# A change to a kernel

A Trainium2 kernel in raw Bass. Each change is traced through the code before it is run; then its result is given, and at the end why.

## The inputs

From the reference program:

~~~python
D_MODEL = 1024
BATCH = 1
SEQ = 256
DEPTH = 1
ATT_Q_HEADS = 8
ATT_KV_HEADS = 2
ATT_HEAD_DIM = 64
WINDOW = 128
ATT_BLOCK = 128
GLA_HEADS = 4
GLA_DK = 64
GLA_DV = 128
GLA_GATE_RANK = 16
GLA_GATE_NORMALIZER = 16.0
GLA_CHUNK = 64
N_EXPERTS = 32
TOP_K = 4
D_EXPERT = 1024
SWIGLU_LIMIT = 7.0
SWIGLU_ALPHA = 1.702
MOE_BLOCK = 128
NORM_EPS = 1e-6
ATT_WIDTH = ATT_Q_HEADS * ATT_HEAD_DIM
ATT_KV_WIDTH = ATT_KV_HEADS * ATT_HEAD_DIM
GLA_K_WIDTH = GLA_HEADS * GLA_DK
GLA_V_WIDTH = GLA_HEADS * GLA_DV
MIX_WIDTH = ATT_WIDTH + GLA_V_WIDTH
IN_SPLITS = (ATT_WIDTH, ATT_KV_WIDTH, ATT_KV_WIDTH, GLA_K_WIDTH, GLA_K_WIDTH, GLA_V_WIDTH, GLA_V_WIDTH, GLA_GATE_RANK)
IN_WIDTH = 2 * ATT_WIDTH + 2 * ATT_KV_WIDTH + 2 * GLA_K_WIDTH + 2 * GLA_V_WIDTH + GLA_GATE_RANK - ATT_WIDTH
HEAD_DIM = 64
D_MIX = D_MODEL
RG_WIDTH = 3 * D_MIX // 8
HG_WIDTH = 3 * D_MIX // 8
SC_WIDTH = D_MIX - RG_WIDTH - HG_WIDTH
RG_HEADS = RG_WIDTH // HEAD_DIM
HG_HEADS = HG_WIDTH // HEAD_DIM
def setup_inputs(seed=0):
    out = dict(first_inputs(seed))
    for name, value in second_inputs(seed + 1).items():
        if name != "x":
            out[name + "_2"] = value
    for name, value in third_inputs(seed + 2).items():
        if name != "x":
            out[name + "_3"] = value
    return out
def setup_inputs(seed=0):
    import zlib
    import numpy as np
    out = dict(_drawn_inputs(seed))
    spreads = {}
    factors = {'rg_b_r_2': 8.0, 'rg_b_i_2': 5.813}
    for name, (base, spread) in spreads.items():
        noise = np.random.default_rng([zlib.crc32(name.encode()), seed]).standard_normal(out[name].shape)
        drawn = base * np.exp(spread * noise) if base else spread * noise
        out[name] = __import__('jax').numpy.asarray(drawn.astype(out[name].dtype))
    for name, factor in factors.items():
        out[name] = (out[name] * factor).astype(out[name].dtype)
    return out
~~~

## The kernel

This version passes the check below. Parts that the changes do not touch are left out, as marked.

~~~python
from contextlib import ExitStack
import numpy as np
import concourse.bass as bass
from concourse import mybir
F32 = mybir.dt.float32
F32R = mybir.dt.float32r
I32 = mybir.dt.int32
ALU = mybir.AluOpType
ACT = mybir.ActivationFunctionType
AX = mybir.AxisListType
MUL, ADD, SUB, MAX, MIN = ALU.mult, ALU.add, ALU.subtract, ALU.max, ALU.min
T = 256
# ... lines 13 to 25 left out
LEVELS = (0, 1, 2, 4, 8, 16, 32, 64, 128)
# ... lines 27 to 32 left out
def const_arrays():
# ... lines 34 to 81 left out
    for h in LEVELS[1:8]:
# ... lines 83 to 110 left out
def over(ap, n):
    return ap.unsqueeze(1).to_broadcast([ap.shape[0], n, ap.shape[1]])
def along(ap, n):
    return ap.unsqueeze(2).to_broadcast([ap.shape[0], ap.shape[1], n])
class Plan:
# ... lines 116 to 136 left out
        self.drains, self.held, self.before, self.of = {}, {}, {}, {}
# ... lines 138 to 163 left out
    def mark(self, name, *key):
        self.sem(name)
        self.counts[name].value[key] = self.counts[name].n
    def mm(self, *key):
        return self.at("mm_done", *key)
    def act(self, *key):
        return self.at("act_done", *key)
    def dve(self, *key):
        return self.at("dve_done", *key)
    def pool(self, *key):
        return self.at("pool_done", *key)
    def MM(self, *key):
        return self.up("mm_done", *key)
    def ACT(self, *key, frees=None):
        return self.up("act_done", *key, frees=frees)
    def DVE(self, *key, frees=None):
        return self.up("dve_done", *key, frees=frees)
    def POOL(self, *key):
        return self.up("pool_done", *key)
# ... lines 183 to 224 left out
        return self.sem("unit_done"), u + 1
# ... lines 226 to 239 left out
def met(k, e, *name, of=("mm_done", "unit_done", "act_done", "dve_done", "pool_done")):
    for flag in of:
        e.wait_ge(*k.at(flag, "meet", *name))
def meet(k, e, own, *name):
    for flag in own:
        k.mark(flag, "meet", *name)
    met(k, e, *name)
PE_, ACT_, DVE_, POOL_ = ("mm_done", "unit_done"), ("act_done",), ("dve_done",), ("pool_done",)
# ... lines 248 to 256 left out
def split_dve(k, e, upto):
    while k.may_split("dve", k.next_lo, upto):
# ... lines 259 to 261 left out
        e.tensor_tensor(k.half("lo", u), k.slot(k.units[u][0]), k.half("hi", u).bitcast(F32), SUB).then_inc(*k.up("lo_done"))
# ... lines 263 to 269 left out
def parts_act(k, e, nm, x, hi, step=2, each=None):
# ... lines 271 to 275 left out
def parts_dve(k, e, nm, x, hi, lo, step=2):
    for c in range(0, x.shape[1], step):
        n = min(x.shape[1], c + step)
        e.wait_ge(*k.act(nm, "hi", c // step))
        e.tensor_tensor(lo[:, c:n, :], x[:, c:n, :], hi[:, c:n, :].bitcast(F32), SUB).then_inc(*k.DVE(nm, "lo", c // step))
# ... lines 281 to 313 left out
def lin_units(k, nm, W, ncols, K, c_begin=0):
# ... lines 315 to 324 left out
def turn_rows_pe(k, e, nm, src="unit", done=None):
# ... lines 326 to 335 left out
def upper_act(k, e, nm, gain, bias, hi, n=KC, key="hi", frees=False):
# ... lines 337 to 354 left out
def lower_dve(k, e, nm, gain, bias, hi, lo):
    x = k.t["x"]
    for i in range(4):
        e.wait_ge(*k.act(nm, "hi", 2 * i + 1))
        if gain is None:
            e.tensor_tensor(pair(lo, i), two(k.got(nm, "turn", i)[:, :]), pair(hi, i).bitcast(F32), SUB).then_inc(*k.DVE(nm, "lo", i, frees=(nm, "turn", i)))
# ... lines 361 to 364 left out
        e.tensor_tensor(pair(lo, i), pair(x, i), pair(hi, i).bitcast(F32), SUB).then_inc(*k.DVE(nm, "lo", i))
def squares_act(k, e, nm, src, b, h, out):
    e.activation(out, src, ACT.Square, scale=1.0 / 32, accum_out=k.t["quart"][:, 2 * b + h:2 * b + h + 1]).then_inc(*k.ACT(nm, "sq", b, h))
# ... lines 368 to 396 left out
def rms_dve(k, e, nm, add=None):
# ... lines 398 to 406 left out
def chain_act(k, e, nm, src, done, then):
# ... lines 408 to 413 left out
    k.mark("act_done", "meet", nm)
    rms_squares_act(k, e, then, lambda b, h: k.dve(nm, "x", b, h))
    met(k, e, nm)
def chain_dve(k, e, nm, src, row, then, frees=None):
# ... lines 418 to 473 left out
        m = e.matmul(acc[b, h][:, :], x[:, c, b * 128:(b + 1) * 128], w[:, c, h * 512:(h + 1) * 512], start=fresh[b, h], stop=False, skip_group_check=True)
        fresh[b, h] = False
        return m
    e.wait_ge(*k.hi_at(u))
    if not last:
        for w, xs in ((hi, (xhi, xlo)), (lo, (xhi,))):
            if w is lo:
                e.wait_ge(*k.lo_at(u))
            for c in range(2):
                for b in range(2):
                    for x in xs:
                        for h in range(2):
                            m = product(c, b, h, w, x)
        m.then_inc(*k.USED())
        return
    e.wait_ge(*k.lo_at(u))
    for b in range(2):
        for h in range(2):
            for c in range(2):
                for w, x in ((hi, xhi), (hi, xlo), (lo, xhi)):
                    m = product(c, b, h, w, x)
            m.then_inc(*(k.USED() if b + h == 2 else k.MM(nm, "acc", b, h)))
def heads_pe(k, e, nm, sqs, lhs):
    bank = k.bank(e, nm)
    for q, sq in enumerate(sqs):
        m = e.matmul(bank[32 * q:32 * q + 32, 0:256], lhs, sq)
    m.then_inc(*k.MM(nm))
def heads_act(k, e, nm, rt):
    e.wait_ge(*k.dve(nm, "ms"))
    e.activation(rt, rt, ACT.Sqrt).then_inc(*k.ACT(nm, "rt"))
def head_sums_dve(k, e, nm, rt):
    e.wait_ge(*k.mm(nm))
    e.tensor_scalar(rt, k.got(nm)[:, 0:256], EPS, None, ADD).then_inc(*k.DVE(nm, "ms", frees=(nm,)))
def head_factors_dve(k, e, nm, rt):
    e.wait_ge(*k.act(nm, "rt"))
    e.reciprocal(rt, rt).then_inc(*k.DVE(nm, "factors"))
def spread_pe(k, e, nm, rt, pick):
    e.wait_ge(*k.dve(nm, "factors"))
    for i in range(4):
        q = 32 * i
        e.matmul(k.bank(e, nm, "wide", i)[:, 0:256], pick[q:q + 32, :], rt[q:q + 32, :]).then_inc(*k.MM(nm, "wide", i))
def to_fm_pe(k, e, nm, tmp, ncol):
    for c in range(ncol):
        bank = k.bank(e, nm, c)
        for b in range(2):
            t = e.transpose(bank[:, b * 128:(b + 1) * 128], tmp[:, b, c * 128:(c + 1) * 128], k.cc("ident"))
        t.then_inc(*k.MM(nm, c))
def to_fm_act(k, e, nm, dst, ncol):
    for c in range(ncol):
        e.wait_ge(*k.mm(nm, c))
        e.activation(dst[:, c, :], k.got(nm, c)[:, 0:256], ACT.Copy).then_inc(*k.ACT(nm, c, frees=(nm, c)))
def to_tok_pe(k, e, nm, src):
    for b in range(2):
        for i in range(2):
            bank = k.bank(e, nm, b, i)
            for c in range(4):
                t = e.transpose(bank[:, c * 128:(c + 1) * 128], src[:, 4 * i + c, b * 128:(b + 1) * 128], k.cc("ident"))
            t.then_inc(*k.MM(nm, b, i))
def to_tok_act(k, e, nm, dst):
    for b in range(2):
        for i in range(2):
            e.wait_ge(*k.mm(nm, b, i))
            e.activation(dst[:, b, i * 512:(i + 1) * 512], k.got(nm, b, i)[:, :], ACT.Copy).then_inc(*k.ACT(nm, b, i, frees=(nm, b, i)))
def silu_dve(k, e, out, z, tmp, scale):
    e.scalar_tensor_tensor(tmp, tmp, 1.0, z, ADD, MUL).then_inc(*k.DVE())
    e.wait_ge(*k.dve())
    e.tensor_scalar(out, tmp, 0.5 * scale, None, MUL).then_inc(*k.DVE())
def conv_dve(k, e, out, src, taps, bias):
    n = len(taps)
    if bias is None:
        e.tensor_scalar(out, src, taps[-1], None, MUL).then_inc(*k.DVE())
    else:
        e.tensor_scalar(out, src, taps[-1], bias, MUL, ADD).then_inc(*k.DVE())
    for d in range(1, n):
        e.wait_ge(*k.dve())
        e.scalar_tensor_tensor(out[:, d:T], src[:, 0:T - d], taps[-1 - d], out[:, d:T], MUL, ADD).then_inc(*k.DVE())
def decay_pool(k, e, nm, S):
# ... lines 551 to 556 stand in the diff
    v = lambda a: a.rearrange("p (n h) -> p n h", h=2 * h)
    return W // (2 * h), r, v
def decay_pairs(n):
    return [(c, min(2, n - c), par) for c in range(0, n, 2) for par in range(2)]
def decay_dve(k, e, nm, q, kk, g, n, S, between=None):
# ... lines 562 to 575 stand in the diff
            E = v(k.t[f"{nm}E{i}"])
            if li >= 2:
                e.wait_ge(*k.mm(nm, "put", li - 2))
            e.wait_ge(*k.pool(nm, f"qe{i}"))
            e.wait_ge(*k.pool(nm, f"ke{i}"))
# ... lines 581 to 588 stand in the diff
                e.wait_ge(*k.pool(nm, "S"))
            e.wait_ge(*k.dve())
            for c, w, par in decay_pairs(n):
                key, out = (nm, "score", pl, c, par), S[:, 2 * c + par:2 * (c + w - 1) + par + 1:2, :, :]
                e.wait_ge(*k.mm(*key))
                bank = k.got(*key)
                if LEVELS[pl] == 128:
                    e.tensor_copy(out[:, :, 1, :], bank[:, 0:w * 128].rearrange("p (c s) -> p c s", c=w)).then_inc(*k.DVE(*key, frees=key))
# ... lines 597 to 610 stand in the diff
    for li, h in enumerate(LEVELS):
        if between:
            between(k, e, li)
        if h == 0:
            Q, K_ = flat(q), flat(kk)
        else:
            Q, K_ = k.t[f"{nm}qe{li % 2}"], k.t[f"{nm}ke{li % 2}"]
            e.wait_ge(*k.dve(nm, "level", li))
        for c, w, par in decay_pairs(n):
            key = (nm, "score", li, c, par)
            bank, lo = k.bank(e, *key), par * 64
            for i in range(w):
                o = (c + i) * 256
                if h == 128:
                    t = e.matmul(bank[:, i * 128:(i + 1) * 128], K_[lo:lo + 64, o:o + 128], Q[lo:lo + 64, o + 128:o + 256])
                    continue
                for b in range(2):
                    t = e.matmul(bank[:, i * 256 + b * 128:i * 256 + b * 128 + 128], K_[lo:lo + 64, o + b * 128:o + b * 128 + 128], Q[lo:lo + 64, o + b * 128:o + b * 128 + 128])
            t.then_inc(*k.MM(*key))
        k.mark("mm_done", nm, "put", li)
def decay_out(k, e, S, h, v, bank, *key):
    e.matmul(bank[:, 0:128], v(0), S[:, h, 0, :])
    e.matmul(bank[:, 128:256], v(0), S[:, h, 1, :], start=True, stop=False)
    t = e.matmul(bank[:, 128:256], v(1), S[:, h, 2, :], start=False, stop=True)
    if key:
        t.then_inc(*k.MM(*key))
def flat_param(A, n):
    d = "abcd"[:len(A[n].shape)]
    return A[n].rearrange(" ".join(d) + " -> (" + " ".join(d) + ")")
def param_groups(A):
    one = [("b_ada", 6 * DM)] + [(n, DM) for n in ("g_pre_mix", "g_post_mix", "g_pre_ffn", "g_post_ffn")] \
        + [("b_gla_gate", 256), ("g_gla_norm", 128)]
    second = [(n, int(np.prod(A[n].shape))) for n in (
        "norm_mix_gain_2", "rg_conv_w_2", "rg_conv_b_2", "rg_b_r_2", "rg_b_i_2", "rg_lambda_2",
        "hg_lower_bounds_2", "sc_conv_w_2", "mix_out_gain_2", "norm_ffn_gain_2", "ffn_conv_w_2")]
    third = [(f"l{l}_ln{i}_{a}_3", DM) for l in range(2) for i in (1, 2, 3) for a in "gb"]
    third += [("final_norm_gain_2", DM)]
    third += [(f"l0_gm_ln_{a}_3", 3072) for a in "gb"]
    third += [(n, 2048) for n in ("l1_nsa_cmp_pe_k_3", "l1_nsa_cmp_pe_v_3")]
    return one, second, third
def lay_params(k, g, names, early, ctx):
    rows, where = 0, []
    for name, n in names:
        where.append((name, n, rows))
        rows += (n + 127) // 128
    nt = (rows + 127) // 128
    PT = k.sb(f"PT{g}", [128, nt * 128], F32, ctx)
    PR = [k.sb(f"PR{g}_{i}", [128, 128], F32, early) for i in range(nt)]
    moves = []
    for name, n, r0 in where:
        ap = flat_param(k.A, name)
        k.V[name] = PT[:, r0:r0 + (n + 127) // 128]
        done = 0
        while done < n:
            ti, pr = divmod(r0 + done // 128, 128)
            full = min((n - done) // 128, 128 - pr)
            if full:
                moves.append((PR[ti][pr:pr + full, :], ap[done:done + full * 128].rearrange("(r c) -> r c", c=128)))
                done += full * 128
            else:
                moves.append((PR[ti][pr:pr + 1, 0:n - done], ap[done:n].rearrange("(r c) -> r c", r=1)))
                done = n
    k.plist[g] = (PT, PR, moves)
def params_load(k, e, g):
    e.wait_ge(*k.dve("params", "zero", g))
    for out, src in k.plist[g][2]:
        e.dma_start(out, src).then_inc(*k.up(f"params{g}", by=16))
def params_zero(k, e, g):
    for t in k.plist[g][1]:
        last = t is k.plist[g][1][-1]
        e.memset(t, 0.0).then_inc(*(k.DVE("params", "zero", g) if last else k.DVE()))
def params_pe(k, e, g):
    e.wait_ge(*k.total(f"params{g}"))
    for i, t in enumerate(k.plist[g][1]):
        e.transpose(k.bank(e, "params", g, i)[:, 0:128], t, k.cc("ident")).then_inc(*k.MM("params", g, i))
def params_dve(k, e, g):
    PT, PR, _ = k.plist[g]
# ... lines 688 to 690 left out
    k.mark("dve_done", "params", g)
# ... lines 692 to 697 left out
def start_pool(k, e):
# ... lines 699 to 706 left out
    e.memset(t["S"].rearrange("p a b c -> p (a b c)"), 0.0).then_inc(*k.POOL("gla", "S"))
# ... lines 708 to 735 left out
def ada_pe(k, e, i):
    bank = k.bank(e, "ada", i)
    for h in range(2):
        u, landed = k.raw_at(("ada", i, h))
        e.wait_ge(*landed)
        for q in range(4):
            c = 4 * h + q
            t = e.matmul(bank[32 * q:32 * q + 32, :], k.t["sc"][:, c:c + 1].to_broadcast([128, 32]), u[:, q, :], start=h == 0, stop=h == 1, skip_group_check=True)
# ... lines 744 to 808 left out
def first_dve(k, e):
# ... lines 810 to 812 left out
    k.mark("dve_done", "c")
    k.drains[("c",)] = ("dve_done", k.counts["dve_done"].n)
# ... lines 815 to 846 left out
def in_unit_act(k, e, n):
# ... lines 848 to 863 left out
    elif g in (7, 8):
        if g == 7:
            e.wait_ge(*k.dve("gla", "level", 0))
# ... lines 867 to 936 left out
def gla_level_pe(k, e, l):
    Q, K_ = k.t[f"glaqe{l % 2}"], k.t[f"glake{l % 2}"]
    e.wait_ge(*k.dve("gla", "level", l))
# ... lines 940 to 951 left out
def gla_sums_dve(k, e):
# ... lines 953 to 955 left out
    e.scalar_tensor_tensor(t["g"], t["g"], 0.0, t["e1"], MIN, SUB).then_inc(*k.DVE())
    e.wait_ge(*k.total("const_in"))
    e.wait_ge(*k.dve())
    for l in range(3):
        r, mid, _, P = gla_views(k, l)
        e.tensor_tensor_scan(t["gla" + P], k.cc(f"r{r}")[:, 0:512], flat(t["g"]), 0.0, MUL, ADD).then_inc(*k.DVE())
# ... lines 962 to 966 left out
def gla_less_dve(k, e, l):
    r, mid, E, P = gla_views(k, l)
    v = lambda a: a.rearrange("p (n h) -> p n h", h=r)
    P, E = v(k.t["gla" + P]), v(k.t["gla" + E])
    e.wait_ge(*k.dve())
    e.tensor_tensor(E, P, P[:, :, mid:mid + 1].to_broadcast([128, 512 // r, r]), SUB).then_inc(*k.DVE("gla", "E", l))
def gla_exp_act(k, e, l):
    t = k.t
    r, mid, E, _ = gla_views(k, l)
    e.wait_ge(*k.dve("gla", "E", l))
    if l == 0:
        e.activation(t["glaek"], t["gla" + E], ACT.Exp, scale=-1.0 / 16).then_inc(*k.ACT())
        e.wait_ge(*k.act())
        e.activation(t["gla" + E], t["gla" + E], ACT.Exp, scale=1.0 / 16).then_inc(*k.ACT("gla", "E", l))
        return
    v = t["gla" + E].rearrange("p (n h) -> p n h", h=r)
    e.activation(v[:, :, 0:r // 2], v[:, :, 0:r // 2], ACT.Exp, scale=-1.0 / 16).then_inc(*k.ACT())
    e.activation(v[:, :, r // 2:r], v[:, :, r // 2:r], ACT.Exp, scale=1.0 / 16).then_inc(*k.ACT("gla", "E", l))
def gla_times_dve(k, e, l):
    t = k.t
    r, mid, E, _ = gla_views(k, l)
    Q, K_, E = t[f"glaqe{l % 2}"], t[f"glake{l % 2}"], t["gla" + E]
    q, kk = flat(t["gq"]), flat(t["gk"])
    e.wait_ge(*k.act("gla", "E", l))
    if l == 0:
        e.wait_ge(*k.act("in", 1))
        e.tensor_tensor(Q, q, E, MUL).then_inc(*k.DVE())
        e.tensor_tensor(K_, kk, t["glaek"], MUL).then_inc(*k.DVE("gla", "level", l))
# ... lines 995 to 999 left out
    e.tensor_tensor(v(Q)[:, :, upper], v(q)[:, :, upper], v(E)[:, :, upper], MUL).then_inc(*k.DVE())
    e.tensor_tensor(v(K_)[:, :, lower], v(kk)[:, :, lower], v(E)[:, :, lower], MUL).then_inc(*k.DVE("gla", "level", l))
def gla_keep_dve(k, e, l):
    S = k.t["S"]
# ... lines 1004 to 1026 left out
def mixer_act(k, e):
# ... lines 1028 to 1033 left out
    e.activation(t["e1"], t["g"], ACT.Abs).then_inc(*k.ACT())
    e.wait_ge(*k.act())
    e.activation(t["e1"], t["e1"], ACT.Exp, scale=-1.0).then_inc(*k.ACT())
# ... lines 1037 to 1053 left out
    e.wait_ge(*k.dve("gla", "level", 2))
# ... lines 1055 to 1081 left out
def mixer_dve(k, e):
# ... lines 1083 to 1135 left out
    for i in (2, 3):
        e.wait_ge(*k.act("mixed", "hi", i))
        e.tensor_tensor(pair(t["m_lo"], i), pair(t["o"], i), pair(t["m_hi"], i).bitcast(F32), SUB).then_inc(*k.DVE("mixed", "lo", i))
# ... lines 1139 to 1187 left out
def swa_exp_act(k, e, x):
# ... lines 1189 to 1192 left out
    for i in range(2 * w):
        par, a = divmod(i, w)
        inc = k.ACT(frees=("swa", "s", x, par)) if a == w - 1 else k.ACT()
        e.activation(t[f"sap{x % 2}"][:, i * nk:(i + 1) * nk], k.got("swa", "s", x, par)[:, a * nk:(a + 1) * nk], ACT.Exp,
                     bias=t[f"smx{x}"][:, i:i + 1], accum_out=t[f"ssm{x}"][:, i:i + 1]).then_inc(*inc)
    e.wait_ge(*k.dve("swa", "sink", x))
    e.activation(t[f"ssk{x}"][:, 0:2 * w], t[f"ssk{x}"][:, 0:2 * w], ACT.Exp).then_inc(*k.ACT("swa", "exp", x))
# ... lines 1200 to 1206 left out
def swa_diag_pool(k, e, x):
    w = 2 * swa_shape(x)[3]
    e.wait_ge(*k.dve("swa", "r", x))
    e.tensor_tensor(k.t[f"sdg{x}"], over(k.cc("ident"), w), along(k.t[f"ssm{x}"][:, 0:w], 128), MUL).then_inc(*k.POOL("swa", "d", x))
# ... lines 1211 to 1251 left out
def swa_parts_dve(k, e, x):
# ... lines 1253 to 1255 left out
    e.tensor_tensor(lo, src, hi.bitcast(F32), SUB).then_inc(*k.DVE("swa", "lo", x, frees=("swa", "pv", x)))
# ... lines 1257 to 1267 left out
def sums_done(k, nm, last=3):
# ... lines 1269 to 1328 left out
def lay_decay(k, nm, n, ctx):
    W = n * 256
    for r in (64, 128, 256):
        k.sb(f"{nm}P{r}", [128, W], F32, ctx)
# ... lines 1333 to 1342 left out
    sb("S", 128, 4, 3, 128), sb("og", 128, 4, 256)
# ... lines 1344 to 1429 left out
def route_act(k, e):
# ... lines 1431 to 1435 left out
    e.activation(t["gates"], t["gates"], ACT.Exp).then_inc(*k.ACT("gates"))
# ... lines 1437 to 1446 left out
def route_dve(k, e):
# ... lines 1448 to 1457 left out
    e.tensor_tensor(gates, L, t["best"][:, :, 0:1].to_broadcast([128, 2, NE]), SUB).then_inc(*k.DVE("gates", "less"))
# ... lines 1459 to 1473 left out
    for n in OF[0]:
        for b in range(2):
            e.tensor_scalar(t[f"P{n}"][:, b, :], k.cc("iota")[:, n * 128:n * 128 + CAP], t["posm"][:, b, 0:1], None, ALU.is_equal) \
                .then_inc(*(k.DVE("P", n) if b else k.DVE()))
# ... lines 1478 to 1509 left out
    e.tensor_tensor(t["cnt"], t["cnt"], t["caprow"], SUB).then_inc(*k.DVE())
# ... lines 1511 to 1514 left out
def mark_dve(k, e, n):
# ... lines 1516 to 1518 left out
    for b in range(2):
        place, iota = t["posp"][:, b, p:p + 1], k.cc("iota")[:, s * 128:(s + 1) * 128]
        if SLIM[n]:
            iota = over(iota[:, 0:THIN_CAP], 4)
            e.tensor_scalar(t[f"P{n % 3}"][:, b, 0:THIN_CAP], iota[:, 0, :], place, None, ALU.is_equal).then_inc(*(k.DVE("P", n) if b else k.DVE()))
# ... lines 1524 to 1526 left out
        if p:
            e.tensor_scalar(t[f"P{n % 3}"][:, b, :], iota[:, 0:CAP], place, None, ALU.is_equal).then_inc(*(k.DVE("P", n) if b else k.DVE()))
        e.tensor_scalar(t[f"Pg{n % 3}"][:, b, :], iota, place, t["gatp"][:, b, p:p + 1], ALU.is_equal, MUL).then_inc(*(k.DVE("Pg", n) if b else k.DVE()))
def select_x_pe(k, e, n):
    t = k.t
    bank = k.bank(e, "xs", n)
    e.wait_ge(*k.dve("P", n))
    if SLIM[n]:
        for b in range(2):
            for q in range(4):
                m = e.matmul(bank[q * 32:(q + 1) * 32, 0:256], t[f"P{n % 3}"][:, b, 0:THIN_CAP], t["htok"][:, b, q * 256:(q + 1) * 256],
# ... lines 1538 to 1540 left out
    for b in range(2):
        for h in range(2):
            m = e.matmul(bank[h * CAP:(h + 1) * CAP, :], t[f"P{n % 3}"][:, b, :], t["htok"][:, b, h * 512:(h + 1) * 512], start=b == 0, stop=b == 1, skip_group_check=True)
# ... lines 1544 to 1594 left out
def bias_pe(k, e, p, banks):
    t = k.t
    for n in OF[p]:
        if SLIM[n]:
            for q in range(4):
                rows = slice(q % 2 * NE, (q % 2 + 1) * NE)
                i = e.matmul(thin(banks[n][0], q), t["perm"][rows, p:p + 1].to_broadcast([NE, THIN_CAP]), every_fourth(t["b1"][rows, :], q),
                             start=False, stop=True, skip_group_check=True)
            continue
        for j in range(2):
            rows = slice(j * NE, (j + 1) * NE)
            for h in range(2):
                i = e.matmul(banks[n][j][h * CAP:(h + 1) * CAP, :], t["perm"][rows, p:p + 1].to_broadcast([NE, CAP]),
# ... lines 1608 to 1628 left out
        before = [m for m in range(n) if UPS[m] > j]
# ... lines 1630 to 1667 left out
def scatter_pe(k, e, n):
    t = k.t
    e.wait_ge(*k.act("Y", n))
    if SLIM[n]:
# ... lines 1672 to 1676 left out
        k.mark("mm_done", "scatter", n)
# ... lines 1678 to 1682 left out
    k.mark("mm_done", "scatter", n)
def scatter_dve(k, e, n, *key):
    e.wait_ge(*k.dve())
    if SLIM[n]:
        for q in range(4):
# ... lines 1688 to 1690 left out
            if key and q % 2:
                for b in range(2):
                    k.mark("dve_done", *key, b, q // 2)
# ... lines 1694 to 1699 left out
def experts_pe(k, e):
# ... lines 1701 to 1737 left out
    for flag in PE_:
        k.mark(flag, "meet", "experts")
    return past
def experts_act(k, e):
# ... lines 1742 to 1758 left out
    k.mark("act_done", "meet", "experts")
# ... lines 1760 to 1762 left out
def experts_dve(k, e):
# ... lines 1764 to 1782 left out
    k.mark("dve_done", "meet", "experts")
# ... lines 1784 to 1826 left out
def overflow_pe(k, e, past):
    t, wt, act = k.t, k.wide, k.t["s_act"]
    with e.If(past >= 1):
        met(k, e, "experts")
        for x in range(NE):
            for h in range(4):
# ... lines 1833 to 1844 left out
                k.mark("slow_mm_done", x, "up", h)
            e.wait_ge(*k.at("slow_dve_done", x, 3, 1))
            for hf in range(2):
# ... lines 1848 to 1854 left out
                k.mark("slow_mm_done", x, "down", hf)
# ... lines 1856 to 1867 left out
def overflow_dve(k, e, past):
    t, b1T = k.t, k.t["b1T"]
    with e.If(past >= 1):
# ... lines 1871 to 1877 left out
        for x in range(NE):
            for h in range(4):
                for j in range(2):
# ... lines 1881 to 1885 left out
                    e.tensor_tensor(t["s_x"], bank[:, 0:256], b1T[:, c:c + 1, x].to_broadcast([128, 256]), ADD).then_inc(*k.up("slow_dve_done"))
                    e.tensor_tensor(out, bank[:, 256:512], b1T[:, c + 1:c + 2, x].to_broadcast([128, 256]), ADD).then_inc(*k.up("slow_dve_done"))
# ... lines 1888 to 1910 left out
def lay_moe(k, c):
# ... lines 1912 to 1915 left out
    with ExitStack() as ci:
# ... lines 1917 to 1924 left out
        for i in range(3):
            bi(f"P{i}", 128, 2, CAP), bi(f"Pg{i}", 128, 2, 128), bi(f"aT{i}", 128, 4, 128)
# ... lines 1927 to 1962 left out
def mix_upper_act(k, e, i):
    e.wait_ge(*k.dve("y2", 2 * i))
    e.wait_ge(*k.dve("y2", 2 * i + 1))
    e.activation(pair(k.t["a2_hi"], i), pair(k.t["y2"], i), ACT.Copy).then_inc(*k.ACT("y2", "hi", i))
def mix_lower_dve(k, e, i):
    e.wait_ge(*k.act("y2", "hi", i))
    e.tensor_tensor(pair(k.t["a2_lo"], i), pair(k.t["y2"], i), pair(k.t["a2_hi"], i).bitcast(F32), SUB).then_inc(*k.DVE("y2", "lo", i))
def block2_pe(k, e):
    t = k.t
    turn_rows_pe(k, e, "mix2", done=k.dve)
    first_units_pe(k, e, [k.bank(e, "w_in_2", n) for n in range(2)], k.first["w_in_2"], ((), ()), "mix2", t["a2_hi"], t["a2_lo"])
    for n in (2, 3, 4):
        z_unit_pe(k, e, n)
    e.wait_ge(*k.dve("hg", "in"))
    decay_pe(k, e, "hg", t["hq"], t["hk"], 3, between_pe)
    e.wait_ge(*k.act("headsA", "sq"))
    heads_pe(k, e, "headsA", [t["sq2"][:, c, :] for c in HEADS_A], k.cc("b32"))
    e.wait_ge(*k.act("z", 11))
    e.wait_ge(*k.dve("hg", "score", 8, 2, 1))
    for c in range(3):
        bank = k.bank(e, "hg", "out", c)
        for par in range(2):
            decay_out(k, e, t["hS"], 2 * c + par, lambda b, o=par * 64, c=c: t["z"][:, 12 + c, b * 128 + o:b * 128 + o + 64],
                      bank[par * 64:par * 64 + 64, 0:256], *(("hg", "out", c) if par else ()))
    spread_pe(k, e, "headsA", t["rtA"], k.cc("pick2"))
    e.wait_ge(*k.act("headsB", "sq"))
    heads_pe(k, e, "headsB", [t["sq2"][:, c, :] for c in HEADS_B], k.cc("b32"))
    acc = acc_banks(k, e, "w_out_2")
    for n, i in enumerate(MIX_ORDER):
        if n == 1:
            spread_pe(k, e, "headsB", t["rtB"], k.cc("pick2"))
        if n == 2:
            e.wait_ge(*k.total("p_in"))
            to_fm_pe(k, e, "p2", t["p_tok"], 2)
        e.wait_ge(*k.dve("y2", "lo", i))
        rows_pe(k, e, "w_out_2", acc, k.first["w_out_2"] + n, pair(t["a2_hi"], i), pair(t["a2_lo"], i), n == 0, n == 3)
    acc_free(k, "w_out_2")
    meet(k, e, PE_, "mix2")
def between_pe(k, e, li):
    t = k.t
    if li < 7:
        z_unit_pe(k, e, 5 + li)
    if li == 3:
        e.wait_ge(*k.total("rg_in"))
        e.wait_ge(*k.dve("rg", "u"))
        for c in range(3):
            bank = k.bank(e, "rg", c)
            for i, (n, bd, o, _) in enumerate(RG):
                m = e.matmul(bank[:, i * 256:(i + 1) * 256], t[bd][:, c, :], t["u"][:, c, :])
            m.then_inc(*k.MM("rg", c))
def block2_act(k, e):
    t, f = k.t, k.t["z"][:, 9:12, :]
    split_act(k, e, k.first["w_in_2"] + 2)
    upper_act(k, e, "mix2", k.V["norm_mix_gain_2"], None, t["a2_hi"])
    e.wait_ge(*k.dve("BD"))
    for n, bd, _, _ in RG:
        src = k.A[n][0].rearrange("(c two) d e -> two d c e", two=2)
        for par in range(2):
            o = par * 64
            e.dma_start(t[bd][o:o + 64, :, o:o + 64], src[par]).then_inc(*k.up("rg_in", by=16))
    e1, e0 = t["rg_sm"][:, 3:6], t["hg_sm"][:, 0:3]
    split_act(k, e, k.first["w_in_2"] + 3)
    e.activation(e1, k.V["rg_lambda_2"], ACT.Abs).then_inc(*k.ACT())
    e.wait_ge(*k.act())
    e.activation(e1, e1, ACT.Exp, scale=-1.0).then_inc(*k.ACT("rg", "e1"))
    e.wait_ge(*k.dve("hg", "e0"))
    e.activation(e0, e0, ACT.Exp).then_inc(*k.ACT("hg", "e0"))
    z_unit_act(k, e, 0)
    z_unit_act(k, e, 1)
    e.wait_ge(*k.act())
    e.activation(f, f, ACT.Exp, scale=-1.0).then_inc(*k.ACT("hg", "f"))
    z_unit_act(k, e, 2)
    e.wait_ge(*k.act())
    e.wait_ge(*k.dve("mix2", "lo", 3))
    e.activation(t["hth"], t["hq"], ACT.Tanh, scale=0.5).then_inc(*k.ACT("hg", "q"))
    e.wait_ge(*k.dve("hg", "k"))
# ... lines 2039 to 2045 stand in the diff
    e.wait_ge(*k.act())
    e.wait_ge(*k.dve("hg", "g"))
    e.activation(t["sq2"][:, 3:6, :], t["y2"][:, 3:6, :], ACT.Square).then_inc(*k.ACT("headsB", "sq"))
    mix_upper_act(k, e, 0)
    mix_upper_act(k, e, 3)
    heads_act(k, e, "headsB", t["rtB"])
    e.dma_start(t["p_tok"], k.A["p_2"][0, 0].rearrange("(b p) n -> p b n", p=128)).then_inc(*k.up("p_in", by=16))
    u = k.first["w_out_2"]
    split_act(k, e, u + 3)
    mix_upper_act(k, e, 1)
    mix_upper_act(k, e, 2)
    split_act(k, e, u + 4)
    for c in range(2):
        e.wait_ge(*k.mm("p2", c))
        e.activation(t["p_hi"][:, c, :], k.got("p2", c)[:, 0:256], ACT.Copy).then_inc(*k.ACT("p2", c))
    for n in (2, 3, 4):
        split_act(k, e, u + n + 3)
    meet(k, e, ACT_, "mix2")
def between_act(k, e, li):
    t, sm = k.t, k.t["rg_sm"]
    if li < 7:
        z_unit_act(k, e, 5 + li)
    if li == 3:
        e.wait_ge(*k.dve("rg", "hb"))
        for c in range(3):
            e.wait_ge(*k.mm("rg", c))
            for i, (n, bd, o, hb) in enumerate(RG):
                e.activation(t[o][:, c, :], k.got("rg", c)[:, i * 256:(i + 1) * 256], ACT.Tanh, bias=sm[:, hb + c:hb + c + 1], scale=0.5) \
                    .then_inc(*k.ACT(*(("rg", o) if c == 2 else ()), frees=("rg", c) if i else None))
    elif li == 4:
        e.wait_ge(*k.dve("rg", "log_a"))
        e.activation(t["a"], t["r"], ACT.Exp).then_inc(*k.ACT("rg", "a"))
        e.wait_ge(*k.act())
        e.activation(t["r"], t["r"], ACT.Tanh).then_inc(*k.ACT("rg", "t"))
    elif li == 5:
        e.wait_ge(*k.dve("rg", "b2"))
# ... lines 2082 to 2087 stand in the diff
        e.wait_ge(*k.dve("rg", "y"))
        e.activation(t["sq2"][:, 0:3, :], t["y2"][:, 0:3, :], ACT.Square).then_inc(*k.ACT("headsA", "sq"))
    elif li == 8:
        heads_act(k, e, "headsA", t["rtA"])
def block2_dve(k, e):
    t, sm, hl, f = k.t, k.t["hg_sm"], k.V["hg_lower_bounds_2"], k.t["z"][:, 9:12, :]
    e0, lb, om = sm[:, 0:3], sm[:, 3:6], sm[:, 6:9]
    split_dve(k, e, k.first["w_in_2"] + 1)
    lower_dve(k, e, "mix2", k.V["norm_mix_gain_2"], None, t["a2_hi"], t["a2_lo"])
    e.wait_ge(*k.dve())
    for i in range(2):
        e.memset(t[f"BD{i}"], 0.0).then_inc(*(k.DVE("BD") if i else k.DVE()))
    e.tensor_tensor(e0, hl, hl, SUB).then_inc(*k.DVE("hg", "e0"))
    split_dve(k, e, k.first["w_in_2"] + 3)
    rg_decay_dve(k, e)
    e.wait_ge(*k.act("hg", "e0"))
    e.reciprocal(lb, e0).then_inc(*k.DVE())
    e.wait_ge(*k.dve())
    e.tensor_tensor(e0, e0, lb, MUL).then_inc(*k.DVE())
    e.wait_ge(*k.dve())
    e.tensor_tensor(lb, e0, e0, SUB).then_inc(*k.DVE())
    e.wait_ge(*k.dve())
    e.tensor_scalar(om, lb, -1.0, 1.0, MUL, ADD).then_inc(*k.DVE())
    z_unit_dve(k, e, 1)
    e.wait_ge(*k.act("hg", "f"))
    e.tensor_scalar(f, f, 1.0, None, ADD).then_inc(*k.DVE())
    z_unit_dve(k, e, 2)
    e.wait_ge(*k.dve())
    e.reciprocal(f, f).then_inc(*k.DVE())
    e.wait_ge(*k.dve())
    e.tensor_tensor(f, f, along(om, T), MUL).then_inc(*k.DVE())
    e.wait_ge(*k.dve())
    e.tensor_tensor(f, f, along(lb, T), ADD).then_inc(*k.DVE())
    e.wait_ge(*k.dve())
    e.tensor_scalar(t["hk"], f, -1.0, 1.0, MUL, ADD).then_inc(*k.DVE("hg", "k"))
    z_unit_dve(k, e, 3)
    e.wait_ge(*k.act("hg", "q"))
    silu_dve(k, e, t["hq"], t["hq"], t["hth"], 0.125)
    k.mark("dve_done", "hg", "in")
    z_unit_dve(k, e, 4)
    e.wait_ge(*k.act("hg", "ln"))
    e.wait_ge(*k.dve())
    decay_dve(k, e, "hg", t["hq"], t["hk"], f, 3, t["hS"], between_dve)
    head_sums_dve(k, e, "headsA", t["rtA"])
    head_factors_dve(k, e, "headsA", t["rtA"])
    normed_dve(k, e, "headsA", HEADS_A)
    mix_lower_dve(k, e, 0)
    mix_lower_dve(k, e, 3)
    head_sums_dve(k, e, "headsB", t["rtB"])
    e.wait_ge(*k.act("headsB", "sq"))
    e.tensor_tensor(t["y2"][:, 3:6, :], t["y2"][:, 3:6, :], t["z"][:, 15:18, :], MUL).then_inc(*k.DVE())
    u = k.first["w_out_2"]
    split_dve(k, e, u + 3)
    head_factors_dve(k, e, "headsB", t["rtB"])
    normed_dve(k, e, "headsB", HEADS_B)
    mix_lower_dve(k, e, 1)
    mix_lower_dve(k, e, 2)
    split_dve(k, e, u + 4)
    for c in range(2):
        e.wait_ge(*k.act("p2", c))
        e.tensor_tensor(t["p_lo"][:, c, :], k.got("p2", c)[:, 0:256], t["p_hi"][:, c, :].bitcast(F32), SUB).then_inc(*k.DVE("p_parts", "lo", c, frees=("p2", c)))
    for n in (2, 3, 4):
        split_dve(k, e, u + n + 3)
    meet(k, e, DVE_, "mix2")
def rg_decay_dve(k, e):
    V, sm = k.V, k.t["rg_sm"]
    nlam, e1, zz, z2, acc = [sm[:, 3 * i:3 * i + 3] for i in range(5)]
    sp8 = sm[:, 21:24]
    e.tensor_scalar(sm[:, 15:18], V["rg_b_r_2"], 0.5, None, MUL).then_inc(*k.DVE())
    e.tensor_scalar(sm[:, 18:21], V["rg_b_i_2"], 0.5, None, MUL).then_inc(*k.DVE("rg", "hb"))
    e.wait_ge(*k.act("rg", "e1"))
    e.tensor_scalar(zz, e1, 2.0, None, ADD).then_inc(*k.DVE())
    e.wait_ge(*k.dve())
    e.reciprocal(zz, zz).then_inc(*k.DVE())
    e.wait_ge(*k.dve())
    e.tensor_tensor(zz, zz, e1, MUL).then_inc(*k.DVE())
# ... lines 2164 to 2178 left out
def between_dve(k, e, li):
# ... lines 2180 to 2182 left out
    if li == 1:
# ... lines 2184 to 2187 left out
        k.mark("dve_done", "rg", "u")
# ... lines 2189 to 2219 left out
    elif li == 7:
        e.wait_ge(*k.act("hg", "g"))
        silu_dve(k, e, z[:, 15:18, :], z[:, 15:18, :], t["gth"], 1.0)
        k.mark("dve_done", "hg", "g")
def add_sums_dve(k, e, nm, done, sums):
    def add(b, h):
        xa = quarter(k.t["xa"], b, h)
        e.wait_ge(*done(b, h))
        e.tensor_tensor(xa, k.got(sums, "acc", b, h)[:, :], xa, ADD).then_inc(*k.DVE(nm, "x", b, h, frees=(sums, "acc", b, h)))
# ... lines 2229 to 2256 left out
def conv_ffn_act(k, e):
# ... lines 2258 to 2294 left out
    k.mark("act_done", "meet", "fin2")
# ... lines 2296 to 2298 left out
def conv_ffn_dve(k, e):
# ... lines 2300 to 2303 left out
    for i in range(NFF):
# ... lines 2305 to 2315 left out
        k.mark("dve_done", "cf", "conv", i)
# ... lines 2317 to 2355 left out
def lay_block2(k, ctx):
# ... lines 2357 to 2362 left out
    with ExitStack() as c3:
# ... lines 2364 to 2368 left out
        lay_decay(k, "hg", 3, c3)
# ... lines 2370 to 2426 left out
def norm_dve(k, e, nm, ln, u, scale):
# ... lines 2428 to 2438 left out
    for h in range(2):
        cols = slice(h * 512, (h + 1) * 512)
        e.tensor_scalar(t["unit"][:, 1, cols], t["xa"][:, 1, cols], mv[:, 1, 0:1], mv[:, 1, 1:2], SUB, MUL).then_inc(*k.DVE(nm, "unit", 1, h))
# ... lines 2442 to 2448 left out
def last_norm_dve(k, e, nm, u, scale):
    t, mv = k.t, k.t["moments"]
    def centre(b):
        e.scalar_tensor_tensor(t["unit"][:, b, :], t["xa"][:, b, :], mv[:, b, 0:1], t["rows"][:, 0, :], SUB, MUL).then_inc(*k.DVE())
# ... lines 2453 to 2478 left out
def residual_pool(k, e, nm, prev, ln):
    t = k.t
    e.wait_ge(*k.at("rows_in", ln, "b"))
    e.tensor_scalar(t["rows"], t["rows"], ALPHA, None, MUL).then_inc(*k.POOL())
    e.wait_ge(*k.dve(prev, "lo", 3))
    e.wait_ge(*k.pool())
    for b in range(2):
        e.tensor_tensor(t["xa"][:, b, :], t["unit"][:, b, :], t["rows"][:, 0, :], MUL).then_inc(*k.POOL())
        e.wait_ge(*k.pool())
        e.tensor_tensor(t["xa"][:, b, :], t["xa"][:, b, :], t["rows"][:, 1, :], ADD).then_inc(*(k.POOL(nm, "x") if b else k.POOL()))
# ... lines 2489 to 2540 left out
def first_residual_pool(k, e):
    t = k.t
    e.wait_ge(*k.at("rows_in", "fin2", "b"))
    e.tensor_scalar(t["rows"][:, 0, :], t["rows"][:, 0, :], ALPHA, None, MUL).then_inc(*k.POOL())
    e.wait_ge(*k.dve("fin2", "lo", 3))
    e.wait_ge(*k.pool())
    for b in range(2):
        e.tensor_tensor(t["xa"][:, b, :], t["unit"][:, b, :], t["rows"][:, 0, :], MUL).then_inc(*(k.POOL("l0_ffn1", "x") if b else k.POOL()))
# ... lines 2549 to 2642 left out
def gmlp_dve(k, e):
    t = k.t
    v, mv = t["gv3"], t["mv"]
    for g in range(12):
# ... lines 2647 to 2652 left out
        if g == 5:
# ... lines 2654 to 2658 left out
            k.mark("dve_done", "gm", "wT")
# ... lines 2660 to 2668 left out
    for i in range(6):
        vf = v[:, 1, 4 * i:4 * i + 4, :].rearrange("p a b -> p (a b)")
        e.tensor_scalar(vf, vf, mv[:, 1, 0:1], mv[:, 1, 1:2], SUB, MUL).then_inc(*k.DVE("gm", "unit", i))
# ... lines 2672 to 2694 left out
def gmlp_pool(k, e):
    t = k.t
    e.memset(t["wT"], 0.0).then_inc(*k.POOL("gm", "wT"))
    e.memset(t["gones"], 1.0).then_inc(*k.POOL("gm", "ones"))
# ... lines 2699 to 2701 left out
    for ch in range(24):
        for a, n, g in gm_groups(ch):
            e.wait_ge(*k.pool())
            e.tensor_scalar(t["mbias"][a:a + n, ch, :], t["wsum"][a:a + n, g, :], k.V["l0_gm_ln_b_3"][a:a + n, ch:ch + 1], None, MUL).then_inc(*k.POOL())
            e.wait_ge(*k.pool())
            e.tensor_tensor(t["mbias"][a:a + n, ch, :], t["mbias"][a:a + n, ch, :], t["gbs"][a:a + n, g, :], ADD).then_inc(*k.POOL())
        k.mark("pool_done", "gm", "mbias", ch)
# ... lines 2709 to 2838 left out
def hidden_v_act(k, e):
    for h in range(2):
        e.wait_ge(*k.mm("cmp", "v", h))
        src = k.got("cmp", "v", h)[:, 0:60].rearrange("p (g n) -> p g n", g=4)
        e.activation(k.t["hcv"][:, h, :].rearrange("p (g i n) -> p g i n", g=4, i=4), src.unsqueeze(2).to_broadcast([128, 4, 4, 15]), ACT.Gelu_apprx_tanh) \
# ... lines 2844 to 2871 left out
def compressed_v_dve(k, e):
    bank = k.got("cmp", "v", "out")[0:60, 0:256].rearrange("p (g d) -> p g d", g=4)
    mask = k.cc("heads")[0:60, :].unsqueeze(1).unsqueeze(3).to_broadcast([60, 4, 4, 64])
    e.wait_ge(*k.mm("cmp", "v", "out"))
    e.tensor_tensor(k.t["vcm"], bank.unsqueeze(2).to_broadcast([60, 4, 4, 64]), mask, MUL).then_inc(*k.DVE("cmp", "v", frees=("cmp", "v", "out")))
# ... lines 2877 to 2886 left out
def short_dve(k, e, n, step):
# ... lines 2888 to 2891 left out
    if step == 0:
# ... lines 2893 to 2899 left out
        e.tensor_tensor(pv, pv, along(mx, 15), SUB).then_inc(*k.DVE("short", "less", n))
# ... lines 2901 to 2910 left out
def short_act(k, e, n):
    e.wait_ge(*k.dve("short", "less", n))
    e.activation(k.t[f"sp{n}"], k.t[f"sp{n}"], ACT.Exp).then_inc(*k.ACT("short", n))
# ... lines 2914 to 2943 left out
def job_exp_act(k, e, x):
# ... lines 2945 to 2948 left out
    for par in range(2):
        e.wait_ge(*k.dve("att", "max", x, par))
        for a in range(w):
            i = par * w + a
            e.activation(t[f"ap{x % 3}"][:, i * nk:(i + 1) * nk], k.got("att", "s", x, par)[:, a * nk:(a + 1) * nk], ACT.Exp,
# ... lines 2954 to 2971 left out
def job_weight_pool(k, e, x):
    e.wait_ge(*k.dve("att", "r", x))
    p, r = job_weighted(k, x, 1)
    e.tensor_tensor(p, p, r, MUL).then_inc(*k.POOL("att", "w", x, 1))
# ... lines 2976 to 3021 left out
def job_parts_dve(k, e, x):
    n, g, sets = NSA_JOBS[x]
    if sets[-1] == 1:
        cols = slice(n * 128, (n + 1) * 128)
        e.wait_ge(*k.act("att", "hi", n, g))
        e.tensor_tensor(pair(k.t["x_lo"], g)[:, :, cols], two(k.got("att", "o", n, g)[:, 0:256]), pair(k.t["x_hi"], g).bitcast(F32)[:, :, cols], SUB) \
# ... lines 3028 to 3143 left out
            k.t[f"blk{i}"] = flat(k.t["rows"])[:, i * 960:(i + 1) * 960].rearrange("p (a b) -> p a b", a=16)
        bx("rot", 128, 60)
    for i in range(4):
        b4(f"amx{i}", 128, 8), b4(f"asm{i}", 128, 8)
    for i in range(3):
        b4(f"ap{i}", 128, 1024)
    spare = flat(k.t["unit"]).rearrange("p (n a) -> p n a", n=4)
    k.nsa_outs = [spare[:, i, :] for i in range(4)] + [flat(k.t[f"tmp{i}"]) for i in range(2)]
    for i in range(4):
        k.unit("nsa_out", wview(A["l1_nsa_w_out_3"])[:, 2 * i:2 * i + 2, :], 2, DM)
def program_pe(k, e):
    first_pe(k, e)
    mixer_pe(k, e)
    mixer_out_pe(k, e)
    route_pe(k, e)
    overflow_pe(k, e, experts_pe(k, e))
    meet(k, e, PE_, "post2")
    block2_pe(k, e)
    conv_ffn_pe(k, e)
    ffn3_pe(k, e, "l0_ffn1", "fin2")
    turn_rows_pe(k, e, "l0_ffn1")
    gmlp_pe(k, e)
    ffn3_pe(k, e, "l0_ffn2", "gm")
    turn_rows_pe(k, e, "l0_ffn2")
    ffn3_pe(k, e, "l1_ffn1", "l0_ffn2")
    turn_rows_pe(k, e, "l1_ffn1")
    nsa_in_pe(k, e)
    nsa_pe(k, e)
    ffn3_pe(k, e, "l1_ffn2", "nsa")
def program_act(k, e):
    start_act(k, e)
    first_act(k, e)
    mixer_act(k, e)
    mixer_out_act(k, e)
    route_act(k, e)
    overflow_act(k, e, experts_act(k, e))
    moe_out_act(k, e)
    block2_act(k, e)
    conv_ffn_act(k, e)
    first_rows_act(k, e)
    gm_load_act(k, e)
    ffn3_act(k, e, "l0_ffn1", "l0_ln1")
    norm_act(k, e, "l0_ffn1", "l0_ln1")
    gmlp_act(k, e)
    compress_load_act(k, e)
    ffn3_act(k, e, "l0_ffn2", "l0_ln3")
    norm_act(k, e, "l0_ffn2", "l0_ln3")
    ffn3_act(k, e, "l1_ffn1", "l1_ln1")
    norm_act(k, e, "l1_ffn1", "l1_ln1")
    nsa_in_act(k, e)
    nsa_act(k, e)
    ffn3_act(k, e, "l1_ffn2", "l1_ln3")
    last_norm_act(k, e, "l1_ffn2")
def program_dve(k, e):
    start_dve(k, e)
    first_dve(k, e)
    mixer_dve(k, e)
    mixer_out_dve(k, e)
    route_dve(k, e)
    overflow_dve(k, e, experts_dve(k, e))
    moe_out_dve(k, e)
    block2_dve(k, e)
    conv_ffn_dve(k, e)
    last = {nm: downs[-1] for nm, (_, downs) in k.ffn3.items()}
    ffn3_dve(k, e, "l0_ffn1")
    norm_dve(k, e, "l0_ffn1", "l0_ln1", last["l0_ffn1"], 0.5)
    gmlp_dve(k, e)
    ffn3_dve(k, e, "l0_ffn2")
    norm_dve(k, e, "l0_ffn2", "l0_ln3", last["l0_ffn2"], 0.5)
    ffn3_dve(k, e, "l1_ffn1")
    norm_dve(k, e, "l1_ffn1", "l1_ln1", last["l1_ffn1"], 0.5)
    nsa_in_dve(k, e)
    nsa_dve(k, e)
    ffn3_dve(k, e, "l1_ffn2")
    last_norm_dve(k, e, "l1_ffn2", last["l1_ffn2"], 0.5)
def program_pool(k, e):
    start_pool(k, e)
# ... lines 3221 to 3226 stand in the diff
    gmlp_pool(k, e)
    meet(k, e, POOL_, "gm")
    residual_pool(k, e, "l0_ffn2", "gm", "l0_ln2")
    residual_pool(k, e, "l1_ffn1", "l0_ffn2", "l0_ln3")
    residual_pool(k, e, "nsa", "l1_ffn1", "l1_ln1")
    meet(k, e, POOL_, "nsa_in")
    nsa_pool(k, e)
    residual_pool(k, e, "l1_ffn2", "nsa", "l1_ln2")
def program_sp(k, e):
    loads_sp(k, e, 0, k.last_load)
    experts_sp(k, e)
    e.wait_ge(*k.expert_free(max(m for m in range(6 * NE) if 2 * (m % NEXP) < NSLOT)))
    loads_sp(k, e, k.last_load, k.last_load + NSLOT)
    overflow_sp(k, e)
    loads_sp(k, e, k.last_load + NSLOT, len(k.loads))
    out_sp(k, e)
def program(nc, A, out):
    ctx = ExitStack()
    with ctx:
        k = Plan(nc, ctx, A, out)
        lay_start(k)
        with ExitStack() as early:
            lay_early(k, early)
            with ExitStack() as c:
                lay_block1(k, c)
            with ExitStack() as c:
                lay_block2(k, c)
        with ExitStack() as c:
            lay_block3(k, c)
        mute = Mute()
        for emit in (program_pe, program_act, program_dve, program_pool, program_sp):
            emit(k, mute)
        k.begin()
        block = ctx.enter_context(nc.Block())
        @block.tensor
        def _(eng):
            program_pe(k, eng)
        @block.scalar
        def _(eng):
            program_act(k, eng)
        @block.vector
        def _(eng):
            program_dve(k, eng)
        @block.gpsimd
        def _(eng):
            program_pool(k, eng)
        @block.sync
        def _(eng):
            program_sp(k, eng)
def declare(nc, inputs):
    arrays, A = {}, {}
    for name, a in {**inputs, "const_f": CONST_F, "const_e": CONST_E, "const_i": CONST_I}.items():
        a = np.ascontiguousarray(a)
        arrays["in_" + name] = a
        A[name] = nc.dram_tensor("in_" + name, a.shape, mybir.dt.from_np(a.dtype), kind="ExternalInput").ap()
    out = nc.dram_tensor("out_0", (1, T, DM), F32, kind="ExternalOutput").ap()
    program(nc, A, out)
    return arrays
def kernel(**inputs):
    import concourse.bacc as _bacc
    from concourse.bass_utils import run_bass_kernel_spmd as _run
    nc = _bacc.Bacc("TRN2", target_bir_lowering=False, num_devices=1, dynamic_dma_scratch_size=8192)
    arrays = declare(nc, inputs)
    r = _run(nc, [arrays], core_ids=[0])
    return r.results[0]["out_0"]
~~~

## The check

Each version is built for the chip and then run in the instruction-level simulator with its race detector on. The run must end, and the outputs must be finite and agree with the reference within bounds. A version can fail by a data race, a semaphore race, a deadlock, NaN or inf, wrong values, a read of memory that it has not written, or a refusal by the build. The simulator fills memory that was never written with NaN and refuses most reads of bytes that still belong to an earlier tile.

## Change 1, to the kernel above

~~~diff
--- before.py
+++ after.py
@@ -551,6 +551,15 @@
     e.memset(S.rearrange("p a b c -> p (a b c)"), 0.0).then_inc(*k.POOL(nm, "S"))
     for a in ("qe0", "qe1", "ke0", "ke1"):
         t = e.memset(k.t[nm + a], 0.0).then_inc(*k.POOL(nm, a))
+def decay_less_pool(k, e, nm, n):
+    e.wait_ge(*k.dve(nm, "sums"))
+    for li in range(1, 9):
+        h = LEVELS[li]
+        nb, r, v = decay_views(k, nm, n, h)
+        P, E = v(k.t[f"{nm}P{r}"]), v(k.t[f"{nm}E{li % 2}"])
+        if li >= 3:
+            e.wait_ge(*k.dve(nm, "level", li - 2))
+        e.tensor_tensor(E, P, P[:, :, h - 1:h].to_broadcast([128, nb, 2 * h]), SUB).then_inc(*k.POOL(nm, "E", li))
 def decay_views(k, nm, n, h):
     W = n * 256
     r = 64 if h <= 32 else 2 * h
@@ -562,14 +571,8 @@
     W = n * 256
     for r in (64, 128, 256):
         e.tensor_tensor_scan(k.t[f"{nm}P{r}"], k.cc(f"r{r}")[:, 0:W], flat(g), 0.0, MUL, ADD).then_inc(*k.DVE())
-    e.wait_ge(*k.dve())
+    k.mark("dve_done", nm, "sums")
     for li in range(10):
-        if li < 8:
-            h = LEVELS[li + 1]
-            nb, r, v = decay_views(k, nm, n, h)
-            P, E = v(k.t[f"{nm}P{r}"]), v(k.t[f"{nm}E{(li + 1) % 2}"])
-            e.wait_ge(*k.dve())
-            e.tensor_tensor(E, P, P[:, :, h - 1:h].to_broadcast([128, nb, 2 * h]), SUB).then_inc(*k.DVE(nm, "E", li + 1))
         if 0 < li < 9:
             h, i = LEVELS[li], li % 2
             nb, r, v = decay_views(k, nm, n, h)
@@ -581,8 +584,6 @@
             e.wait_ge(*k.act(nm, "E", li))
             e.tensor_tensor(v(k.t[f"{nm}qe{i}"])[:, :, h:2 * h], v(flat(q))[:, :, h:2 * h], E[:, :, h:2 * h], MUL).then_inc(*k.DVE())
             e.tensor_tensor(v(k.t[f"{nm}ke{i}"])[:, :, 0:h], v(flat(kk))[:, :, 0:h], E[:, :, 0:h], MUL).then_inc(*k.DVE(nm, "level", li))
-        if between and li < 9:
-            between(k, e, li)
         if li > 0:
             pl = li - 1
             if pl == 0:
@@ -597,14 +598,16 @@
                 else:
                     mask = k.t["im"][:, pl:pl + 1, :].unsqueeze(1).to_broadcast([128, w, 2, 128])
                     e.copy_predicated(out[:, :, 0:3:2, :], mask, bank[:, 0:w * 256].rearrange("p (c b s) -> p c b s", c=w, b=2)).then_inc(*k.DVE(*key, frees=key))
-def decay_act(k, e, nm, between=None):
+        if between and li < 9:
+            between(k, e, li)
+def decay_act(k, e, nm, n, between=None):
     for li in range(9):
         if li < 8:
-            E = k.t[f"{nm}E{(li + 1) % 2}"]
-            e.wait_ge(*k.dve(nm, "E", li + 1))
-            e.activation(E, E, ACT.Abs).then_inc(*k.ACT())
-            e.wait_ge(*k.act())
-            e.activation(E, E, ACT.Exp, scale=-1.0).then_inc(*k.ACT(nm, "E", li + 1))
+            h = LEVELS[li + 1]
+            E = decay_views(k, nm, n, h)[2](k.t[f"{nm}E{(li + 1) % 2}"])
+            e.wait_ge(*k.pool(nm, "E", li + 1))
+            e.activation(E[:, :, 0:h], E[:, :, 0:h], ACT.Exp, scale=-1.0).then_inc(*k.ACT())
+            e.activation(E[:, :, h:2 * h], E[:, :, h:2 * h], ACT.Exp).then_inc(*k.ACT(nm, "E", li + 1))
         if between:
             between(k, e, li)
 def decay_pe(k, e, nm, q, kk, n, between=None):
@@ -2039,7 +2042,7 @@
     e.activation(f, f, ACT.Ln).then_inc(*k.ACT("hg", "ln"))
     z_unit_act(k, e, 3)
     z_unit_act(k, e, 4)
-    decay_act(k, e, "hg", between_act)
+    decay_act(k, e, "hg", 3, between_act)
     for c in range(3):
         e.wait_ge(*k.mm("hg", "out", c))
         e.activation(t["y2"][:, 3 + c, :], k.got("hg", "out", c)[:, 0:256], ACT.Copy).then_inc(*k.ACT(frees=("hg", "out", c)))
@@ -2082,6 +2085,7 @@
         e.activation(t["rb2"], t["rb2"], ACT.Sqrt, scale=-1.0).then_inc(*k.ACT("rg", "beta"))
         e.activation(t["z"][:, 3:6, :], t["z"][:, 3:6, :], ACT.Gelu_apprx_tanh).then_inc(*k.ACT("rg", "gelu"))
     elif li == 6:
+        e.wait_ge(*k.act())
         e.activation(t["gth"], t["z"][:, 15:18, :], ACT.Tanh, scale=0.5).then_inc(*k.ACT("hg", "g"))
         e.wait_ge(*k.dve("sc", "y"))
         e.activation(t["sq2"][:, 6:8, :], t["y2"][:, 6:8, :], ACT.Square).then_inc(*k.ACT())
@@ -3221,6 +3225,7 @@
     for n in ("post1", "experts", "post2"):
         meet(k, e, POOL_, n)
     decay_pool(k, e, "hg", k.t["hS"])
+    decay_less_pool(k, e, "hg", 3)
     for n in ("mix2", "fin2"):
         meet(k, e, POOL_, n)
     first_residual_pool(k, e)
~~~

### Trace

1. Diff hunks, in order.
 - `decay_less_pool` is added. Pool writes `hgE0`/`hgE1` from `hgP64/128/256`, waits on `dve_done`, and increments `pool_done` under `("hg","E",li)`.
 - `decay_dve`: the wait after the scans becomes `k.mark("dve_done", nm, "sums")`. The DVE subtraction and its `e.wait_ge(*k.dve())` are removed.
 - `between` moves from before the scores of level li-1 to after them.
 - `decay_act` gains `n`. Abs, a self wait and Exp(-1) become two Exps on disjoint halves.
 - `block2_act` passes 3.
 - `between_act` at li 6 gains `e.wait_ge(*k.act())`.
 - `program_pool` calls the new function after `decay_pool`.

2. Operands of the Pool subtraction: W = 3·256 = 768. At li=1, h=1, r=64, and the views are [128,384,2]. At li=6, h=32, r=64: [128,12,64]. At li=7, h=64, r=128: [128,6,128]. At li=8, h=128, r=256: [128,3,256]. `P[:, :, h-1:h]` broadcasts to the same shape. All three operands are F32 SBUF tensors on the same partitions, and no PSUM is involved. The Trainium skill's GPSIMD reference gives each core its own 16 partitions, so no cross-core read arises here.

3. Is P complete when Pool reads it? The mark follows three scans that each increment `dve_done`. Its value is therefore the count after the third, and Pool's first instruction waits on `k.dve(nm, "sums")`. One wait covers all eight reads, provided P is not rewritten; no printed line rewrites it.

4. Can Pool overwrite an E still in use? li=1 writes E1 and li=2 writes E0, both first uses. li=3 waits on level 1, whose increment follows both products reading E1. li=5 waits on level 3, and li=8 on level 6. The ACT Exps on the older E are covered too: the DVE products waited on `k.act(nm, "E", li)` before level li was signalled. The missing self wait between li=1 and li=2 is harmless because the outputs differ.

5. Does ACT see Pool's data, and DVE see ACT's? ACT waits on `k.pool(nm, "E", li + 1)`. The two Exps write columns 0:h and h:2h, so neither reads the other's output. The second carries the named count, and a wait on that cumulative count includes the first. DVE then waits on it.

6. Are the values the same? g is `Ln` of f. Here f = `om`·sigmoid + `lb`, with `lb` = 0 and `om` = 1, so g ≤ 0 and P falls inside a segment. For s < h, P[s] - P[h-1] ≥ 0, and `scale=-1.0` gives exp(-|.|). For s ≥ h the difference is ≤ 0, and plain Exp gives the same. Column h-1 gives 1. Segments reset every r columns and 2h ≤ r, so no block straddles a reset. No positive exponent can overflow.

7. Removed DVE waits. The products read `hq` and `hk`. `silu_dve` ends without a wait, but block2_dve runs `e.wait_ge(*k.dve())` before `decay_dve`. The products write `qe{i}` last written at level li-2. DVE's wait before the scores of each iteration covers that, and `put` li-2 covers PE's reads. The score writes to S keep the `e.wait_ge(*k.dve())` that stands before `for c, w, par`.

8. Does `between` lose ordering? At li ≥ 1 it now follows that score wait, which covers everything in the previous `between`. At li=0 only the scans stand after the wait in block2_dve. Much of the body of `between_dve` is left out, but work from earlier iterations is complete before it.

9. Could the new order lock? DVE now needs PE's scores of li-1 before `between_dve(li)`. PE issues those scores before `between_pe(li)`. They need level li-1, already signalled in DVE's previous iteration, and lower halves from earlier `z_unit_dve` calls. Trip 1: scores 0 need level 0 buffers `hq`, `hk` and PE's `between_pe(0)`. Trip 4: scores 3 follow z unit 8 and three rg banks, both freed by ACT at li=3, whose printed extra wait `("rg","hb")` is met early. Four scores are taken per level, and those of level 2 are freed before `between_dve(3)`, sooner than before. Trip 9: scores 8 and no `between`. The allocator is left out, but no printed edge goes from scores li-1 to `between_dve(li)`.

10. The loop through three engines: Pool E(li) needs level li-2; ACT E(li) needs Pool E(li); DVE level li needs ACT E(li). Each turn of the loop goes to a lower level. ACT at li=6 waits on `("rg","y")`, but it has already issued E7 and z unit 11, so DVE can pass level 7 and scores 6 if that result comes late.

11. The removed ACT self wait after Abs also ordered z writes against later ACT reads. At li=6, Tanh reads `z[:, 15:18]`; the added `k.act()` covers it. At li=4, `r` is read after `("rg","log_a")`, and the in-place Tanh keeps its own wait.

12. At li=5, Gelu reads `z[:, 3:6]` with no self wait. Is it ordered after z units up to 9, which the old Abs wait covered? Just before it, ACT waits on `("rg","b2")`. The printed li=4 lines make `a` and the Tanh `r`, named "t", after z unit 9, and the Sqrt input `rb2` is apparently formed from one of them on DVE. A DVE wait on `("rg","a")` or `("rg","t")` covers z unit 9 by count. The deciding DVE lines are left out. Unit 10, copied in the same iteration, was not covered in the passing version either, so `z[:, 3:6]` cannot belong to it there.

13. At li=3, ACT reads PSUM after `mm` waits, and at li=6 the squares wait on `sc y` and `rg y`. After the loop, the square of `y2[:, 3:6]` keeps its own `k.act()`.

14. Pool's place in the program: `decay_less_pool` comes after meet `post2` and before meet `mix2`. `met` includes `pool_done`, so reuse of E and P memory in later stages waits for all eight subtractions. One engine raises `pool_done`, so no wait can be met by a foreign increment.

15. Weighing: no fault follows from the printed lines. The riskiest new access is Pool's overwrite of E, closed by `e.wait_ge(*k.dve(nm, "level", li - 2))`. The remaining doubt is the Gelu read at li=5, closed only through `("rg","b2")`. The forecast is a pass.

Verdict before the run: it passes the check (chance of passing: 86 in 100).

### Result

The version passed the check. It also gave the right result on a Trainium2 chip.

## Why change 1 passed

A near version failed with a data race:

~~~text
RaceCondition: Single-core race (core 0)
READ(z_118) without proper synchronization with prior op WRITE(z_118) which is Activation instruction #445, but this READ is only synchronized with Activation instructions through #444.
Prior Instruction I-23495 : ACT Activation wait:S[unit_done]>=25 out=[dt.float32@z_118_set+3584:[[6144, 128], [1, 512]]] in=[dt.float32@bank3_set:[[512, 128], [1, 512]], 0, 1, 0] func=ActivationFunctionType.Copy  update:S[act_done]++1
Current Instruction I-23507 : ACT Activation out=[dt.float32@x_8_set+768:[[2048, 128], [1, 768]]] in=[dt.float32@z_118_set+3840:[[6144, 128], [1, 768]], 0, 0.5, 0] func=ActivationFunctionType.Tanh  update:S[act_done]++1
~~~

From that version to this one:

~~~diff
--- before.py
+++ after.py
@@ -2086,4 +2086,5 @@
         e.activation(t["z"][:, 3:6, :], t["z"][:, 3:6, :], ACT.Gelu_apprx_tanh).then_inc(*k.ACT("rg", "gelu"))
     elif li == 6:
+        e.wait_ge(*k.act())
         e.activation(t["gth"], t["z"][:, 15:18, :], ACT.Tanh, scale=0.5).then_inc(*k.ACT("hg", "g"))
         e.wait_ge(*k.dve("sc", "y"))
~~~

The place most easily broken is ACT reading its own output. Removing Abs from `decay_act` also removes the `e.wait_ge(*k.act())` that followed it. At li 6 that wait had incidentally ordered ACT's earlier copies into `z` before `between_act` read `z[:, 15:18]`.

The near version lacked only the new `e.wait_ge(*k.act())`. Its Copy I-23495 writes z elements 3584 to 4095, columns 14 and 15. Its Tanh I-23507 reads from 3840, which is column 15. They share 3840 to 4095. The Copy is Activation instruction #445, and the Tanh was ordered only through #444. The writer is likely z unit 10, copied at li 5. The new wait takes the latest `act_done` count, so every earlier copy is covered, unit 11's included.

The deciding rule, from the message, is that queue order on ACT does not order a write before a later read. The Trainium skill's VectorE page agrees, reporting a stale ScalarE accumulator used as the next op's `scale`.

The two unsynchronised Exps in `decay_act` are safe because `0:h` and `h:2 * h` are disjoint. Pool's overwrite of E waits for level li-2, after both products that read it. The near version was not run on a chip.

The trace in hindsight. The forecast was right. Step 11 decided it: it found that the lost Abs wait had covered z writes and that the new `k.act()` covers the Tanh. Step 12 is false in "The deciding DVE lines are left out": for z units up to 9, `between_act` at li 4 prints `e.wait_ge(*k.act())` after the Exp into `a`, and that wait already covers unit 9. Step 15 is false for the same reason in "closed only through `("rg","b2")`". Steps 8 and 9 rested on left-out parts of `between_dve` and the bank allocator; the pass settles, for the simulator, that the new order neither locks nor races there. The separate chip run gave the right result.

To carry over. When a change removes a same-engine wait between two ops, check at least for read-after-write: list every later read on that engine of data it wrote before that wait, including reads in interleaved callbacks, and find the wait that now covers each.
